# A change to a kernel

A Trainium2 kernel in raw Bass. Each change is traced through the code before it is run; then its result is given, and at the end why.

## The inputs

From the reference program:

~~~python
D_MODEL = 1024
BATCH = 1
SEQ = 256
DEPTH = 2
GRID_W = 64
CTX_LEN = 256
DIFF_HEADS = D_MODEL // 256
DIFF_QK_DIM = 64
DIFF_V_DIM = 2 * DIFF_QK_DIM
DIFF_WIDTH = DIFF_HEADS * DIFF_V_DIM
GLA_HEADS = D_MODEL // 256
GLA_DK = 64
GLA_DV = 128
GLA_WIDTH = GLA_HEADS * GLA_DV
GLA_GATE_RANK = 16
GLA_GATE_NORMALIZER = 16.0
GLA_CHUNK = 64
MIX_WIDTH = DIFF_WIDTH + GLA_WIDTH
Q_BLOCK = 128
ROPE_THETA = 10000.0
D_FF = 2816
N_EXPERTS = 8
TOP_K = 2
N_DENSE = (DEPTH + 1) // 2
N_MOE = DEPTH // 2
N_MOD = 6
EPS = 1e-6
IN_SIZES = (2 * DIFF_HEADS * DIFF_QK_DIM, 2 * DIFF_HEADS * DIFF_QK_DIM, DIFF_WIDTH, GLA_HEADS * GLA_DK, GLA_HEADS * GLA_DK, GLA_WIDTH, GLA_WIDTH, 2 * GLA_GATE_RANK)
IN_OFFSETS = tuple(int(o) for o in np.cumsum(IN_SIZES)[:-1])
N_IN = int(sum(IN_SIZES))
kernel_name = 'hybrid_diffattn_gla_moe_dit_block'
_drawn_inputs = setup_inputs
def setup_inputs(seed: int = 0) -> dict:
    key = jax.random.key(seed)
    ks = jax.random.split(key, 24)
    f32 = jnp.float32
    nrm = lambda k, shape, s: jax.random.normal(k, shape, f32) * s
    gain = lambda k, shape: 1.0 + 0.02 * jax.random.normal(k, shape, f32)
    return {
        'x': nrm(ks[0], (BATCH, SEQ, D_MODEL), 1.0),
        'c': nrm(ks[1], (BATCH, D_MODEL), 1.0),
        'ctx': nrm(ks[2], (BATCH, CTX_LEN, D_MODEL), 1.0),
        'c_ctx': nrm(ks[3], (D_MODEL,), 1.0),
        'w_mod': nrm(ks[4], (DEPTH, D_MODEL, N_MOD * D_MODEL), 0.5 * D_MODEL ** -0.5),
        'b_mod': nrm(ks[5], (DEPTH, N_MOD * D_MODEL), 0.02),
        'g_pre_mix': gain(ks[6], (DEPTH, D_MODEL)),
        'g_post_mix': gain(ks[7], (DEPTH, D_MODEL)),
        'g_pre_ffn': gain(ks[8], (DEPTH, D_MODEL)),
        'g_post_ffn': gain(ks[9], (DEPTH, D_MODEL)),
        'w_in': nrm(ks[10], (DEPTH, D_MODEL, N_IN), D_MODEL ** -0.5),
        'gla_gate_w2': nrm(ks[11], (DEPTH, 2, GLA_GATE_RANK, GLA_HEADS * GLA_DK), GLA_GATE_RANK ** -0.5),
        'gla_gate_b': nrm(ks[12], (DEPTH, 2, GLA_HEADS * GLA_DK), 0.1),
        'diff_lambda': nrm(ks[13], (DEPTH, 4, DIFF_QK_DIM), 0.1),
        'diff_subln': gain(ks[14], (DEPTH, DIFF_V_DIM)),
        'gla_onorm': gain(ks[15], (DEPTH, GLA_DV)),
        'w_out': nrm(ks[16], (DEPTH, MIX_WIDTH, D_MODEL), MIX_WIDTH ** -0.5),
        'ffn_w1': nrm(ks[17], (N_DENSE, D_MODEL, D_FF), D_MODEL ** -0.5),
        'ffn_w3': nrm(ks[18], (N_DENSE, D_MODEL, D_FF), D_MODEL ** -0.5),
        'ffn_w2': nrm(ks[19], (N_DENSE, D_FF, D_MODEL), D_FF ** -0.5),
        'router': nrm(ks[20], (N_MOE, D_MODEL, N_EXPERTS), D_MODEL ** -0.5),
        'moe_w1': nrm(ks[21], (N_MOE, N_EXPERTS, D_MODEL, D_FF), D_MODEL ** -0.5),
        'moe_w3': nrm(ks[22], (N_MOE, N_EXPERTS, D_MODEL, D_FF), D_MODEL ** -0.5),
        'moe_w2': nrm(ks[23], (N_MOE, N_EXPERTS, D_FF, D_MODEL), D_FF ** -0.5),
    }
def setup_inputs(seed=0):
    import zlib
    import numpy as np
    out = dict(_drawn_inputs(seed))
    spreads = {}
    factors = {'g_pre_mix': 3.208,
     'g_post_mix': 4.336,
     'g_post_ffn': 5.976,
     'diff_lambda': 2.978,
     'diff_subln': 4.358,
     'gla_onorm': 3.93}
    for name, (base, spread) in spreads.items():
        noise = np.random.default_rng([zlib.crc32(name.encode()), seed]).standard_normal(out[name].shape)
        drawn = base * np.exp(spread * noise) if base else spread * noise
        out[name] = __import__('jax').numpy.asarray(drawn.astype(out[name].dtype))
    for name, factor in factors.items():
        out[name] = (out[name] * factor).astype(out[name].dtype)
    return out
~~~

## The kernel

This version passes the check below. Parts that the changes do not touch are left out, as marked.

~~~python
from contextlib import ExitStack
import concourse.bass as bass
from concourse import mybir
F32 = mybir.dt.float32
F32R = mybir.dt.float32r
I32 = mybir.dt.int32
ACT = mybir.ActivationFunctionType
ALU = mybir.AluOpType
X_AXIS = mybir.AxisListType.X
P = 128
D_MODEL, CTX, LAT, DEPTH = 1024, 256, 256, 2
T = CTX + LAT
TILES = T // P
KT = D_MODEL // P
HEADS, QK, VD = 4, 64, 128
WIDTH = HEADS * VD
RANK = 16
CHUNK = 64
D_FF = 2816
FT = D_FF // P
EXPERTS = 8
N_MOD = 6
GRID_W = 64
ROPE_THETA = 10000.0
EPS = 1e-6
LAM_INIT = (0.2, 0.35550906759096937)
UNIT = 2048
RING = 3
MOD_A = 2 * D_MODEL // 256
MOD_UNITS = N_MOD * D_MODEL // 256
IN_F, IN_K = 6, 6
OUT_UNITS = D_MODEL // 256
UP_UNITS, DOWN_UNITS = FT, FT // 2
FC = D_FF // 256
EXPERT_UNITS = 3 * FC
# ... lines 36 to 51 left out
U, N_UNITS = unit_numbers()
C_IDENT, C_TRI, C_UPPER, C_ONES, C_PERM, C_IOTA = 0, 128, 384, 512, 640, 768
C_SELB, C_SELC, C_EPS, C_DESC, N_CONST = 1024, 1280, 1282, 1283, 1296
V_C, V_CC = 0, 8
V_LAYER, V_STRIDE = 16, 66
V_GPM, V_GPF, V_SUB, V_ON, V_BMOD = 0, 8, 16, 17, 18
N_COLS = V_LAYER + DEPTH * V_STRIDE + 4
def token_tiles(l, stage):
    return range(TILES) if l == 0 or stage == "mix" else range(CTX // P, TILES)
def mod_steps(part):
    units = range(MOD_A) if part == "a" else range(MOD_A, MOD_UNITS)
    for j in units:
        yield "mod", j
        if j > units[0]:
            yield "modx", j - 1
    yield "modx", units[-1]
def is_gate(j):
    return (j // 4) in (2, 5)
def chunk_order(d):
    n = CTX // CHUNK
    return list(range(2 * n)) if d == 0 else list(range(n))[::-1] + list(range(n, 2 * n))[::-1]
# ... lines 73 to 85 left out
STEPS = expert_steps()
def attn_items(l):
    return [(h, t) for t in token_tiles(l, "out") for h in range(HEADS)]
def gla_items(l):
    return [(h, t) for t in token_tiles(l, "out") for h in range(HEADS)]
def psum_jobs():
    out = []
    for l in range(DEPTH):
# ... lines 94 to 125 left out
        else:
            out += [("H2", q) for q in range(4)] + [("LG",), ("POS",)]
    return {key: n for n, key in enumerate(out)}
JOBS = psum_jobs()
BANKS = 8
BASE = 16512
A_RAW, A_HI, A_LO = 0, 6144, 12288
A_X = 18432
A_ACTT = 22528
A_GATE = 30720
A_V, A_GV, A_GG, A_GQ, A_GK = 34816, 36864, 38912, 40960, 41984
A_GL, A_GT, A_OD, A_GLRT = 43008, 45056, 47104, 49152
A_CONST = 49664
A_COLS = A_CONST + N_CONST
A_WSM = A_COLS + N_COLS
A_GW2 = A_WSM + 576
A_AM = A_GW2 + 512
A_STAT = A_AM + 512
A_ROUTE = A_OD + 1024
A_AT, A_ATS, A_SIL = A_V, 46080, 48128
def release_points():
    at = {}
    for l in range(DEPTH):
        for j in range(MOD_UNITS):
            at[(U["mod_a", l] + j) if j < MOD_A else (U["mod_b", l] + j - MOD_A)] = ("job", JOBS["mod", l, j])
        for u in range(IN_F):
            at[U["in", l] + u] = ("job", JOBS["F", l, 2 * u + 1])
        for u in range(IN_K):
            at[U["in", l] + IN_F + u] = ("job", JOBS["K", l, u, 1])
        for u in range(OUT_UNITS):
            at[U["out", l] + u] = ("job", JOBS["Y", l, u, 1 if l == 0 else 0])
    for j in range(UP_UNITS):
        at[U["up", 0] + j] = ("job", JOBS["GU", 0, j, 1])
    for i in range(DOWN_UNITS):
        at[U["down", 0] + i] = ("tile", 2 * i + 1) if i < DOWN_UNITS - 1 else ("job", JOBS["D", 0, TILES - 1, 1])
    return at
RELEASE = release_points()
PASSES = ((0, 0), (0, 1), (1, 0))
def n_keys(t):
    return CTX if t < CTX // P else T
TURN_BANK = 3
def up_bank(c, tau):
    return c % 2 if tau == 0 else 2
def build(nc, ctx, units, x_in, ctx_in, const_in, cols_in, wsm_in, gw2_in, lam_in, rope_in, aux_in, out):
    def at(name, offset, shape, dt=F32):
        size = 1
        for s in shape[1:]:
            size *= s
        return nc.alloc_sbuf_tensor_at(name, shape, dt, offset=BASE + 4 * offset)
    stat_at = [A_STAT]
    def stat(name, n, dt=F32):
        here = stat_at[0]
        stat_at[0] += -(-n // 8) * 8
        return at(name, here, [P, n], dt)
    raw = at("raw", A_RAW, [P, RING, UNIT])
    w_hi = at("w_hi", A_HI, [P, RING, UNIT], F32R)
    w_lo = at("w_lo", A_LO, [P, RING, UNIT], F32R)
    X = at("X", A_X, [P, TILES, D_MODEL])
    act_hi = at("act_hi", A_ACTT, [P, KT, T], F32R)
    act_lo = at("act_lo", A_ACTT + 4096, [P, KT, T], F32R)
# ... lines 186 to 202 left out
    GT = at("GT", A_GT, [P, 4, T])
# ... lines 204 to 215 left out
    c_cols = at("c_cols", A_GL + 3072, [P, KT, P], F32R)
    lam_in_sb = at("lam_in_sb", A_GL, [P, DEPTH, 2, 2, QK])
    lam_prod = at("lam_prod", A_GL + 512, [P, DEPTH, 2, QK])
    mod_row = at("mod_row", A_OD, [4, 2, 256])
    mod_row_b = at("mod_row_b", A_GQ, [4, 2, 256])
# ... lines 221 to 253 left out
    row_max, neg_max, row_sum, row_inv = (at(n, stat_at[0] + 8 * i, [P, 2, 2]) for i, n in
                                          enumerate(("row_max", "neg_max", "row_sum", "row_inv")))
# ... lines 256 to 261 left out
    psum = nc.alloc_psum_tensor("psum", [P, BANKS, 512], F32)
# ... lines 263 to 266 left out
    def sem(name):
        if name not in sems:
            sems[name] = nc.alloc_semaphore(name)
        return sems[name]
    loaded, x_loaded, rope_loaded, gw2_loaded, aux_loaded, stored = (
        sem(n) for n in ("loaded", "x_loaded", "rope_loaded", "gw2_loaded", "aux_loaded", "stored"))
    arrived = [sem(f"arrived{s}") for s in range(RING)]
    hi_ready, lo_ready, units_used = sem("hi_ready"), sem("lo_ready"), sem("units_used")
    filled = sem("filled")
    emptied = [sem(f"emptied{b}") for b in range(BANKS)]
    def bank(key):
        return psum[:, JOBS[key] % BANKS, :]
    def wait_filled(eng, key):
        eng.wait_ge(filled, JOBS[key] + 1)
    def wait_copied(eng, key):
        eng.wait_ge(emptied[JOBS[key] % BANKS], JOBS[key] // BANKS + 1)
    def wait_emptied(pe, key):
        if JOBS[key] >= BANKS:
            pe.wait_ge(emptied[JOBS[key] % BANKS], JOBS[key] // BANKS)
    def wait_released(eng, n):
        kind, count = RELEASE[n]
        eng.wait_ge(filled if kind == "job" else sem("down_tiles"), count + 1)
    def esem(name, tau):
        return sem(f"e_{name}{tau}")
    def wait_expert_unit_used(eng, e, m):
        before = m < 0
        m %= EXPERT_UNITS
        for c, here in enumerate(STEPS):
            for name, unit, chunk in (("half", here.get("up", (-1,))[0], c), ("up", here.get("up", (-1,))[-1], c),
                                      ("down", here.get("down", -1), c - 2)):
                if unit == m:
                    for tau in range(2):
                        eng.wait_ge(esem(name, tau), (e + (0 if before else 1)) * FC + (chunk + 1))
    def both(eng, many, work, signals):
        work(0)
        with eng.If(many):
            work(1)
            eng.nop()
        with eng.Else():
            for name, count in signals:
                eng.sem_inc(esem(name, 1), count)
    rt = stat("rt", 12)
    assert BASE + 4 * stat_at[0] <= nc.sbuf_usable_end, stat_at[0]
    weights, acts = (w_hi, w_lo), (act_hi, act_lo)
    y_mix_of, y_ffn_of, y_moe_of = (lambda t: y_mix[:, t, :]), (lambda t: y_ffn[:, t, :]), (lambda t: y_moe[:, t - 2, :])
    block = ctx.enter_context(nc.Block())
    @block.sync
    def _(sp):
        def load(slot, n):
            sp.dma_start(raw[:, slot, :], units[bass.ds(n, 1)].rearrange("a p n -> (a p) n")).then_inc(arrived[slot], 16)
        for n in range(RING):
            load(n, n)
        rounds = N_UNITS // RING
        with sp.Fori(1, rounds) as i:
            for s in range(RING):
                sp.wait_ge(lo_ready, i * RING + (s - RING + 1))
                load(s, i * RING + s)
        for n in range(rounds * RING, N_UNITS):
            sp.wait_ge(lo_ready, n - RING + 1)
            load(n % RING, n)
        sp.wait_ge(sem("x_ffn1"), 2)
# ... lines 328 to 335 left out
        for l in range(DEPTH):
            pool.wait_ge(sem("lam_ready") if l == 0 else sem("x_ffn0"), 1 if l == 0 else TILES)
            pool.memset(c_cols[:, :, :].bitcast(F32), 0.0).then_inc(sem("c_zero"), 1)
            pool.wait_ge(filled, JOBS["T", l, "mix", 0] + 1)
            pool.dma_start(rope[:, :, :], rope_in).then_inc(rope_loaded, 16)
            if l == 1:
                pool.wait_ge(filled, JOBS["Z", 0, TILES - 1] + 1)
            pool.dma_start(gw2[:, :], gw2_in[l]).then_inc(gw2_loaded, 16)
            pool.wait_ge(sem(f"gexp{l}"), 16)
            pool.memset(c_cols[:, :, :].bitcast(F32), 0.0).then_inc(sem("c_zero"), 1)
            pool.wait_ge(sem(f"merged{l}"), 2)
            pool.dma_start(aux[:, :, :], aux_in[l]).then_inc(aux_loaded, 16)
    @block.scalar
    def _(act):
        split = [0]
        def split_upto(n):
            while split[0] <= min(n, U["moe", 1] - 1):
                i = split[0]
                act.wait_ge(arrived[i % RING], 16 * (i // RING + 1))
                if i >= RING:
                    wait_released(act, i - RING)
                act.activation(w_hi[:, i % RING, :], raw[:, i % RING, :], ACT.Copy).then_inc(hi_ready, 1)
                split[0] += 1
        def copy_out(key, dst, src, scale=1.0):
            wait_filled(act, key)
            act.activation(dst, src, ACT.Copy, scale=scale).then_inc(emptied[JOBS[key] % BANKS], 1)
        for dst, src in ((const, const_in), (cols, cols_in), (wsm, wsm_in)):
            act.dma_start(dst[:, :], src).then_inc(loaded, 16)
        act.dma_start(lam_in_sb[:, :, :, :, :].rearrange("p a b c d -> p (a b c d)"),
                      lam_in.to_broadcast([P, DEPTH * 4 * QK])).then_inc(loaded, 16)
        for i, src in enumerate((ctx_in, x_in)):
            act.dma_start(X[:, 2 * i:2 * i + 2, :],
                          src.rearrange("(t p) d -> p t d", p=P)).then_inc(x_loaded, 16)
        act.wait_ge(loaded, 64)
        act.activation(c_act[:, :], cols[:, 0:16], ACT.Silu).then_inc(sem("c_act"), 1)
        act.wait_ge(sem("lam_sum"), 1)
        act.activation(lam_exp[:, :], lam_sum[:, :], ACT.Exp).then_inc(sem("lam_exp"), 1)
        def modulation(l, part):
            u0 = U[f"mod_{part}", l] - (0 if part == "a" else MOD_A)
            n = 2 * l + (part == "b")
            act.wait_ge(sem("c_act"), 1)
            act.wait_ge(sem("c_zero"), n + 1)
            for i in range(2):
                act.activation(c_cols[:, :, 2 * i], c_act[:, 8 * i:8 * i + 8], ACT.Copy).then_inc(sem("c_hi"), 1)
            row = mod_row if part == "a" else mod_row_b
            for kind, j in mod_steps(part):
                if kind == "mod":
                    split_upto(u0 + j + 2)
                    if not is_gate(j):
                        if j - 2 >= (0 if part == "a" else MOD_A):
                            wait_filled(act, ("modx", l, j - 2))
                        copy_out(("mod", l, j), row[:, j % 2, :], bank(("mod", l, j))[0:4, 0:256])
# ... lines 388 to 391 left out
        def mean_square(name, l, stage, tiles, src, junk, wait):
            done = sem(f"{name}_{stage}{l}")
            for n, t in enumerate(tiles):
                wait(n)
                if n:
                    act.wait_ge(done, n)
                act.activation(junk(t), src(t), ACT.Square, accum_out=ssq[:, t:t + 1]).then_inc(done, 1)
            act.wait_ge(done, len(tiles))
            act.activation(std[:, tiles[0]:TILES], ssq[:, tiles[0]:TILES], ACT.Sqrt, bias=eps,
                           scale=1.0 / D_MODEL).then_inc(done, 1)
        def norm(l, stage):
            tiles = token_tiles(l, stage)
            source, count = {("mix", 0): (x_loaded, 32), ("mix", 1): (sem("x_ffn0"), TILES),
                             ("ffn", 0): (sem("x_mix0"), TILES), ("ffn", 1): (sem("x_mix1"), 2)}[stage, l]
            mean_square("norm", l, stage, tiles, lambda t: X[:, t, :], lambda t: xn[:, t, :],
                        lambda n: act.wait_ge(source, count))
        def halves(l, stage):
            return (0, 1) if l == 0 or stage == "mix" else (1,)
        def modulated(l, stage):
            w = 0 if stage == "mix" else 1
            act.wait_ge(sem(f"scale{l}"), 4 * (w + 1))
            for k in range(KT):
# ... lines 414 to 423 left out
                if len(sides) == 2:
                    wait_copied(act, key)
                    act.activation(act_hi[:, k, :], hf[:, k % RING, :], ACT.Copy).then_inc(sem(f"act_hi_{stage}{l}"), 1)
        def in_projection(l):
            act.activation(glr_hi[:, :, :], wsm[:, l * 256:(l + 1) * 256].rearrange("p (k n) -> p k n", n=32),
                           ACT.Copy).then_inc(sem(f"glr_hi{l}"), 1)
            for u in range(IN_F):
                split_upto(U["in", l] + u + 2)
                for f in (2 * u, 2 * u + 1):
                    dst = (qT[:, f, :] if f < 4 else kT[:, f - 4, :] if f < 8 else
                           gqT[:, f - 8, :] if f < 10 else gkT[:, f - 10, :])
                    copy_out(("F", l, f), dst, bank(("F", l, f)), QK ** -0.5 if f in (8, 9) else 1.0)
            for u in range(IN_K):
                split_upto(U["in", l] + IN_F + u + 2)
# ... lines 438 to 442 left out
        def attention(l):
            items = attn_items(l)
            n = len(items)
            for i in range(n + 2):
                if i < n:
                    b, keys = i % 2, n_keys(items[i][1])
                    act.wait_ge(sem(f"neg_max{l}"), i + 1)
                    if i >= 2:
                        wait_filled(act, ("PT", l, i - 2))
# ... lines 452 to 470 left out
        def head_std(l, dst, src, last):
            t0 = 4 * token_tiles(l, "out")[0]
            wait_copied(act, last)
            act.activation(dst[:, t0:16], src[:, t0:16], ACT.Sqrt, bias=eps, scale=1.0 / VD).then_inc(sem(f"head_std{l}"), 1)
# ... lines 475 to 510 left out
        def merged(l):
            lo = token_tiles(l, "out")[0] * P
            for f in range(KT):
                key = ("MT", l, f)
                wait_filled(act, key)
                if f >= RING:
                    act.wait_ge(sem(f"act_lo_out{l}"), f - RING + 1)
                gain = sub_gain[:, l:l + 1] if f < 4 else cols[:, V_LAYER + l * V_STRIDE + V_ON:][:, 0:1]
                act.activation(hf[:, f % RING, lo:T], bank(key)[:, lo:T], ACT.Copy, scale=gain).then_inc(
                    emptied[JOBS[key] % BANKS], 1)
                wait_copied(act, key)
                act.activation(act_hi[:, f, lo:T], hf[:, f % RING, lo:T], ACT.Copy).then_inc(sem(f"act_hi_out{l}"), 1)
        def out_projection(l):
            for u in range(OUT_UNITS):
                split_upto(U["out", l] + u + 2)
                for g in range(2 if l == 0 else 1):
                    key, t = ("Y", l, u, g), 2 * g if l == 0 else 2
                    copy_out(key, y_mix[:, t:t + 2, u * 256:(u + 1) * 256], bank(key).rearrange("p (t n) -> p t n", t=2))
            act.wait_ge(sem(f"act_lo_out{l}"), KT)
            mean_square("post", l, "mix", token_tiles(l, "out"), y_mix_of, lambda t: y_junk[:, :],
                        lambda n: wait_copied(act, key))
        def dense_ffn():
# ... lines 533 to 539 left out
            for f in range(FT):
# ... lines 541 to 543 left out
                if f >= 2:
                    act.wait_ge(sem("down_tiles"), f - 1)
                act.activation(ffn_hi[:, f % 2, :], ffnT[:, f, :], ACT.Copy).then_inc(sem("ffn_hi"), 1)
            for t in range(TILES):
                for h in range(2):
# ... lines 549 to 563 left out
            out_projection(l)
            norm(l, "ffn")
            modulated(l, "ffn")
            if l == 0:
                dense_ffn()
        for q in range(4):
            key = ("H2", q)
            wait_filled(act, key)
            act.activation(h2_hi[:, q // 2, (q % 2) * 512:(q % 2 + 1) * 512], bank(key), ACT.Copy).then_inc(sem("h2_hi"), 1)
        act.wait_ge(sem("top_gap"), 1)
        act.activation(rt[:, 4:6], rt[:, 4:6], ACT.Exp).then_inc(sem("top_exp"), 1)
        wait_copied(act, ("POS",))
        with act.Fori(0, EXPERTS) as e:
            many = act.value_load(counts_i[0:1, bass.ds(e, 1)], min_val=0, max_val=LAT) > P
            split_m = [0]
            def split_expert(m_max):
                while split_m[0] <= min(m_max, EXPERT_UNITS - 1):
                    m = split_m[0]
                    n = U["moe", 1] + m
                    act.wait_ge(arrived[n % RING], e * (16 * EXPERT_UNITS // RING) + 16 * (n // RING + 1))
                    wait_expert_unit_used(act, e, m - RING)
                    act.activation(w_hi[:, n % RING, :], raw[:, n % RING, :], ACT.Copy).then_inc(hi_ready, 1)
                    split_m[0] += 1
            def gathered(tau):
                for b in range(2):
                    act.wait_ge(esem("gather", tau), e * 4 + (b + 1))
                    act.activation(xt_hi[:, 4 * b:4 * b + 4, tau, :], psum[:, 4 + b, :].rearrange("p (k n) -> p k n", n=P),
                                   ACT.Copy).then_inc(esem("xt_hi", tau), 1)
            def silu(c, tau):
                act.wait_ge(esem("up", tau), (e + 1) * FC + (c + 1))
                if c:
                    act.wait_ge(esem("act", tau), e * FC + c)
                act.activation(e_sil[:, tau, :], psum[:, up_bank(c, tau), 0:256], ACT.Silu).then_inc(esem("sil", tau), 1)
            def turned(c, tau):
                act.wait_ge(esem("turn", tau), e * FC + (c + 1))
                if c >= 2:
                    act.wait_ge(esem("down", tau), (e + 1) * FC + (c - 1))
                act.activation(eT_hi[:, tau, c % 2, :], psum[:, TURN_BANK, 0:256], ACT.Copy).then_inc(esem("eT_hi", tau), 1)
            def scattered(tau):
                act.wait_ge(esem("selT", tau), e + 1)
                act.activation(selT[:, :, :], psum[:, TURN_BANK, 0:256].rearrange("p (t n) -> p t n", t=2),
                               ACT.Copy).then_inc(esem("selT_copy", tau), 1)
                act.wait_ge(esem("down", tau), (e + 2) * FC)
                if tau:
                    act.wait_ge(esem("scatter", 0), (e + 1) * 4)
                for h in range(2):
                    act.activation(ey_hi[:, h * 512:(h + 1) * 512], psum[:, 4 + 2 * tau + h, :], ACT.Copy).then_inc(
                        esem("ey_hi", tau), 1)
            split_expert(2)
            both(act, many, gathered, [("xt_hi", 2)])
            for c in range(FC + 2):
                here = STEPS[c]
                if "up" in here:
                    split_expert(here["up"][1] + 2)
                    both(act, many, lambda tau: silu(c, tau), [("sil", 1)])
                else:
                    split_expert(EXPERT_UNITS - 1)
                if 1 <= c <= FC:
                    both(act, many, lambda tau: turned(c - 1, tau), [("eT_hi", 1)])
            both(act, many, scattered, [("selT_copy", 1), ("ey_hi", 2)])
        for tau in range(2):
            act.wait_ge(esem("added", tau), EXPERTS * 4 + 1)
        mean_square("post", 1, "ffn", (2, 3), y_moe_of, lambda t: y_junk[:, :], lambda n: None)
    @block.vector
    def _(dve):
        steps = [0]
        def link(ins):
            steps[0] += 1
            ins.then_inc(sem("dve_step"), 1)
            dve.wait_ge(sem("dve_step"), steps[0])
        split = [0]
        def split_upto(n):
            while split[0] <= min(n, U["moe", 1] - 1):
                i = split[0]
                dve.wait_ge(hi_ready, i + 1)
                dve.tensor_tensor(w_lo[:, i % RING, :], raw[:, i % RING, :], w_hi[:, i % RING, :].bitcast(F32),
                                  ALU.subtract).then_inc(lo_ready, 1)
                split[0] += 1
        def empties(ins, key):
            ins.then_inc(emptied[JOBS[key] % BANKS], 1)
        dve.wait_ge(loaded, 64)
        link(dve.tensor_tensor(lam_prod[:, :, :, :], lam_in_sb[:, :, :, 0, :], lam_in_sb[:, :, :, 1, :], ALU.mult))
        dve.tensor_reduce(lam_sum[:, :], lam_prod[:, :, :, :].rearrange("p a b d -> p (a b) d"), X_AXIS,
                          ALU.add).then_inc(sem("lam_sum"), 1)
        dve.wait_ge(sem("lam_exp"), 1)
        for l in range(DEPTH):
            dve.scalar_tensor_tensor(neg_lam[:, l:l + 1], lam_exp[:, 2 * l + 1:2 * l + 2], LAM_INIT[l],
                                     lam_exp[:, 2 * l:2 * l + 1], ALU.subtract, ALU.subtract)
            ins = dve.tensor_scalar(sub_gain[:, l:l + 1], cols[:, V_LAYER + l * V_STRIDE + V_SUB:][:, 0:1],
                                    1.0 - LAM_INIT[l], None, ALU.mult)
        ins.then_inc(sem("lam_ready"), 1)
        def modulation(l, part):
            u0 = U[f"mod_{part}", l] - (0 if part == "a" else MOD_A)
            n = 2 * l + (part == "b")
            dve.wait_ge(sem("c_hi"), 2 * n + 2)
            for i in range(2):
                dve.tensor_tensor(c_cols[:, :, 2 * i + 1], c_act[:, 8 * i:8 * i + 8],
                                  c_cols[:, :, 2 * i].bitcast(F32), ALU.subtract).then_inc(sem("c_lo"), 1)
            for kind, j in mod_steps(part):
                key = (kind, l, j)
                c0 = (j % 4) * 256
                if kind == "mod":
                    split_upto(u0 + j + 2)
                    if is_gate(j):
# ... lines 668 to 676 left out
                        dve.tensor_tensor(mod_row_b[:, j % 2, :], mod_row_b[:, j % 2, :], aux[:, 1, c0:c0 + 256],
                                          ALU.mult).then_inc(sem(f"gate_row{l}"), 1)
                elif not is_gate(j):
                    w, s, k = (0 if j < 12 else 1), (j // 4) % 3, 2 * (j % 4)
# ... lines 681 to 686 left out
                    if s == 1:
                        gain = cols[:, base + (V_GPM if w == 0 else V_GPF) + k:][:, 0:2].unsqueeze(2).to_broadcast([P, 2, 2])
                        wait_copied(dve, key)
                        dve.scalar_tensor_tensor(dst, dst, 1.0, gain, ALU.add, ALU.mult).then_inc(sem(f"scale{l}"), 1)
        def norm(l, stage):
            tiles = token_tiles(l, stage)
            dve.wait_ge(sem(f"norm_{stage}{l}"), len(tiles) + 1)
            link(dve.reciprocal(rstd[:, tiles[0]:TILES], std[:, tiles[0]:TILES]))
            for t in tiles:
                dve.tensor_scalar(xn[:, t, :], X[:, t, :], rstd[:, t:t + 1], None, ALU.mult).then_inc(
                    sem(f"xn_{stage}{l}"), 1)
        def low_parts(l, stage, lo):
            for k in range(KT):
                dve.wait_ge(sem(f"act_hi_{stage}{l}"), k + 1)
                dve.tensor_tensor(act_lo[:, k, lo:T], hf[:, k % RING, lo:T], act_hi[:, k, lo:T].bitcast(F32),
                                  ALU.subtract).then_inc(sem(f"act_lo_{stage}{l}"), 1)
        def in_projection(l):
            dve.wait_ge(sem(f"glr_hi{l}"), 1)
            dve.tensor_tensor(glr_lo[:, :, :], wsm[:, l * 256:(l + 1) * 256].rearrange("p (k n) -> p k n", n=32),
                              glr_hi[:, :, :].bitcast(F32), ALU.subtract).then_inc(sem(f"glr_lo{l}"), 1)
            split_upto(U["mod_b", l] - 1)
            key = ("glrT", l)
            wait_filled(dve, key)
            empties(dve.tensor_copy(glrT[0:32, :], bank(key)[0:32, :]), key)
        def rotate(l):
            cos, sin = (rope[:, i:i + 1, :].to_broadcast([P, 2, LAT]) for i in range(2))
            dve.wait_ge(rope_loaded, 16 * (l + 1))
            for b in range(4):
                key = ("rope", l, b)
                dst = (qT if b < 2 else kT)[:, 2 * (b % 2):2 * (b % 2) + 2, CTX:T]
                wait_filled(dve, key)
                empties(dve.tensor_tensor(rope_tmp[:, :, :], bank(key).rearrange("p (h n) -> p h n", h=2), sin,
                                          ALU.mult), key)
                link(dve.tensor_tensor(dst, dst, cos, ALU.mult))
                wait_copied(dve, key)
                dve.tensor_tensor(dst, dst, rope_tmp[:, :, :], ALU.add).then_inc(sem(f"roped{l}"), 1)
                dve.wait_ge(sem(f"roped{l}"), b + 1)
        def attention(l):
            items = attn_items(l)
            n = len(items)
            for i in range(n + 1):
                if i < n:
                    b, keys = i % 2, n_keys(items[i][1])
                    for j in range(2):
                        wait_filled(dve, ("S", l, i, j))
                        ins = dve.tensor_reduce(row_max[:, b, j:j + 1], bank(("S", l, i, j))[:, 0:keys], X_AXIS, ALU.max)
                    link(ins)
                    dve.tensor_scalar(neg_max[:, b, :], row_max[:, b, :], -QK ** -0.5, None, ALU.mult).then_inc(
                        sem(f"neg_max{l}"), 1)
                if i >= 1:
                    b, keys = (i - 1) % 2, n_keys(items[i - 1][1])
                    for j in range(2):
                        wait_copied(dve, ("S", l, i - 1, j))
                    link(dve.reciprocal(row_inv[:, b, :], row_sum[:, b, :]))
                    link(dve.tensor_scalar(row_inv[:, b, 1:2], row_inv[:, b, 1:2], neg_lam[:, l:l + 1], None, ALU.mult))
                    link(dve.tensor_scalar(probs[:, b, 1, 0:keys], probs[:, b, 1, 0:keys], row_inv[:, b, 1:2], None,
                                           ALU.mult))
                    dve.scalar_tensor_tensor(probs[:, b, 0, 0:keys], probs[:, b, 0, 0:keys], row_inv[:, b, 0:1],
                                             probs[:, b, 1, 0:keys], ALU.mult, ALU.add).then_inc(sem(f"probs{l}"), 1)
            heads_normed(l, od, od_std, od_rstd, 1)
        def heads_normed(l, dst, s, r, count):
            t0 = token_tiles(l, "out")[0]
            dve.wait_ge(sem(f"head_std{l}"), count)
            link(dve.reciprocal(r[:, 4 * t0:16], s[:, 4 * t0:16]))
            part = dst[:, t0:TILES, :].rearrange("p t (h n) -> p (t h) n", n=P)
            dve.tensor_tensor(part, part, r[:, 4 * t0:16].unsqueeze(2).to_broadcast([P, 16 - 4 * t0, P]),
                              ALU.mult).then_inc(sem(f"merged{l}"), 1)
        def gla(l):
            wait_copied(dve, ("O", l, len(attn_items(l)) - 1))
            for t in range(TILES):
                key = ("Z", l, t)
                dve.wait_ge(sem(f"zabs{l}"), t + 1)
                empties(dve.tensor_scalar(gl[:, t, :], bank(key), 0.0, None, ALU.min), key)
            for t in range(TILES):
                wait_copied(dve, ("Z", l, t))
                dve.wait_ge(sem(f"gate_log{l}"), TILES + t + 1)
                dve.tensor_tensor(gl[:, t, :], gl[:, t, :], zabs[:, t, :], ALU.subtract).then_inc(sem(f"gl{l}"), 1)
            last_of, mid_of = (CHUNK - 1, 0), (CHUNK // 2 - 1, CHUNK // 2)
            view = lambda a: a.rearrange("p (c n) -> p c n", n=CHUNK)
            for dp in range(4):
                d = dp // 2
                wait_copied(dve, ("G", l, dp))
                g = view(GT[:, dp, :])
                at_chunk = lambda i: g[:, :, i:i + 1].to_broadcast([P, T // CHUNK, CHUNK])
                dve.tensor_tensor(view(gexp[:, 0, dp, :]), g, at_chunk(mid_of[d]), ALU.subtract).then_inc(sem(f"gsub{l}"), 1)
                dve.tensor_tensor(view(gexp[:, 2, dp, :]), at_chunk(last_of[d]), g, ALU.subtract).then_inc(sem(f"gsub{l}"), 1)
            for dp in range(4):
                d, pair = divmod(dp, 2)
                dve.wait_ge(sem(f"gexp{l}"), 4 * dp + 4)
                link(dve.tensor_copy(decay[:, dp, :], view(gexp[:, 3, dp, :])[:, :, last_of[d]]))
                for kind, other in ((2, gkT), (0, gqT), (1, gkT), (3, gqT)):
                    dve.tensor_tensor(gexp[:, kind, dp, :], gexp[:, kind, dp, :], other[:, pair, :],
                                      ALU.mult).then_inc(sem(f"gmul{l}"), 1)
            for dp in range(4):
                order = chunk_order(dp // 2)
                for n in range(7):
# ... lines 783 to 789 left out
                    else:
                        ins = dve.scalar_tensor_tensor(states[:, dp, after, :], states[:, dp, here, :],
                                                       decay[:, dp, here:here + 1], ds, ALU.mult, ALU.add)
                    if n in (5, 6):
                        empties(ins, key)
                        wait_copied(dve, key)
                    else:
                        link(ins)
            for i, (h, t) in enumerate(gla_items(l)):
                key = ("M", l, i)
                wait_filled(dve, key)
# ... lines 801 to 810 left out
            wait_copied(dve, ("OG", l, len(gla_items(l)) - 1))
            link(dve.tensor_tensor(og[:, t0:TILES, :], og[:, t0:TILES, :], gg[:, t0:TILES, :], ALU.mult))
            heads_normed(l, og, og_std, og_rstd, 2)
        def residual(l, stage, y):
            tiles = token_tiles(l, "out")
            dve.wait_ge(sem(f"post_{stage}{l}"), len(tiles) + 1)
            link(dve.reciprocal(rstd[:, tiles[0]:TILES], std[:, tiles[0]:TILES]))
            w = 0 if stage == "mix" else 1
            for j in range(8, 12) if w == 0 else range(20, 24):
                wait_copied(dve, ("modx", l, j))
            for t in tiles:
                link(dve.scalar_tensor_tensor(y(t), y(t), rstd[:, t:t + 1],
                                              gate[:, w, 0 if t < 2 else 1, :], ALU.mult, ALU.mult))
                dve.tensor_tensor(X[:, t, :], X[:, t, :], y(t), ALU.add).then_inc(sem(f"x_{stage}{l}"), 1)
        def dense_ffn():
            for j in range(UP_UNITS):
                split_upto(U["up", 0] + j + 2)
                wait_copied(dve, ("GU", 0, j, 0))
                key = ("GU", 0, j, 1)
                wait_filled(dve, key)
                empties(dve.tensor_tensor(ffnT[:, j, :], ffn_sil[:, j % 2, :], bank(key), ALU.mult), key)
            for f in range(FT):
                split_upto(U["down", 0] + f // 2 + 1)
                dve.wait_ge(sem("ffn_hi"), f + 1)
                dve.tensor_tensor(ffn_lo[:, f % 2, :], ffnT[:, f, :], ffn_hi[:, f % 2, :].bitcast(F32),
                                  ALU.subtract).then_inc(sem("ffn_lo"), 1)
        for l in range(DEPTH):
            split_upto(U["mod_a", l] + 2)
# ... lines 839 to 855 left out
        for q in range(4):
            key = ("H2", q)
            part = slice((q % 2) * 512, (q % 2 + 1) * 512)
            dve.wait_ge(sem("h2_hi"), q + 1)
            empties(dve.tensor_tensor(h2_lo[:, q // 2, part], bank(key), h2_hi[:, q // 2, part].bitcast(F32),
                                      ALU.subtract), key)
        link(dve.memset(y_moe[:, :, :], 0.0))
        field = lambda i: route[:, :, i, :]
        two = lambda i: rt[:, 2 * i:2 * i + 2]
        wide = lambda a: a.unsqueeze(2).to_broadcast([P, 2, EXPERTS])
        LOGIT, FIRST, SECOND, TAKEN, POSITION, WEIGHT = range(6)
# ... lines 867 to 870 left out
        wait_copied(dve, key)
        for n, pick in enumerate((FIRST, SECOND)):
            link(dve.tensor_reduce(two(n), field(LOGIT), X_AXIS, ALU.max))
            link(dve.tensor_tensor(field(pick), field(LOGIT), wide(two(n)), ALU.is_equal))
            link(dve.tensor_tensor(field(pick), field(pick), descending, ALU.mult))
            link(dve.tensor_reduce(two(3), field(pick), X_AXIS, ALU.max))
            link(dve.tensor_tensor(field(pick), field(pick), wide(two(3)), ALU.is_equal))
            if n == 0:
                link(dve.scalar_tensor_tensor(field(LOGIT), field(FIRST), -3.0e38, field(LOGIT), ALU.mult, ALU.add))
        dve.tensor_tensor(two(2), two(1), two(0), ALU.subtract).then_inc(sem("top_gap"), 1)
        dve.tensor_tensor(field(TAKEN), field(FIRST), field(SECOND), ALU.add).then_inc(sem("taken"), 1)
        dve.wait_ge(sem("top_exp"), 1)
        link(dve.tensor_scalar(two(4), two(2), 1.0, None, ALU.add))
        link(dve.reciprocal(two(4), two(4)))
        link(dve.tensor_tensor(two(5), two(4), two(2), ALU.mult))
        link(dve.tensor_tensor(field(FIRST), field(FIRST), wide(two(4)), ALU.mult))
        link(dve.tensor_tensor(field(SECOND), field(SECOND), wide(two(5)), ALU.mult))
        link(dve.tensor_tensor(field(WEIGHT), field(FIRST), field(SECOND), ALU.add))
        key = ("POS",)
        wait_filled(dve, key)
        dve.tensor_copy(field(POSITION), bank(key)[:, 0:2 * EXPERTS].rearrange("p (t e) -> p t e", t=2))
        empties(dve.tensor_copy(counts_i[:, :], bank(key)[:, 2 * EXPERTS:3 * EXPERTS]), key)
        wait_copied(dve, key)
        for tau in range(2):
            dve.sem_inc(esem("added", tau), 1)
        with dve.Fori(0, EXPERTS) as e:
            many = dve.value_load(counts_i[0:1, bass.ds(e, 1)], min_val=0, max_val=LAT) > P
            split_m = [0]
            def split_expert(m_max):
                while split_m[0] <= min(m_max, EXPERT_UNITS - 1):
                    n = U["moe", 1] + split_m[0]
                    dve.wait_ge(hi_ready, e * EXPERT_UNITS + (n + 1))
                    dve.tensor_tensor(w_lo[:, n % RING, :], raw[:, n % RING, :], w_hi[:, n % RING, :].bitcast(F32),
                                      ALU.subtract).then_inc(lo_ready, 1)
                    split_m[0] += 1
            def gathered(tau):
                for b in range(2):
                    dve.wait_ge(esem("gather", tau), e * 4 + (b + 3))
                    dve.tensor_copy(xt_lo[:, 4 * b:4 * b + 4, tau, :],
                                    psum[:, 6 + b, :].rearrange("p (k n) -> p k n", n=P)).then_inc(esem("xt_lo", tau), 1)
            def product(c, tau):
                dve.wait_ge(esem("sil", tau), e * FC + (c + 1))
                if c >= 2:
                    dve.wait_ge(esem("turn", tau), e * FC + (c - 1))
                dve.tensor_tensor(e_act[:, tau, c % 2, :], e_sil[:, tau, :], psum[:, up_bank(c, tau), 256:512],
                                  ALU.mult).then_inc(esem("act", tau), 1)
            def turned(c, tau):
                dve.wait_ge(esem("eT_hi", tau), e * FC + (c + 1))
                dve.tensor_tensor(eT_lo[:, tau, c % 2, :], psum[:, TURN_BANK, 0:256],
                                  eT_hi[:, tau, c % 2, :].bitcast(F32), ALU.subtract).then_inc(esem("eT_lo", tau), 1)
            def scattered(tau):
                for h in range(2):
                    dve.wait_ge(esem("ey_hi", tau), e * 2 + (h + 1))
                    part = slice(h * 512, (h + 1) * 512)
                    dve.tensor_tensor(ey_lo[:, part], psum[:, 4 + 2 * tau + h, :], ey_hi[:, part].bitcast(F32),
                                      ALU.subtract).then_inc(esem("ey_lo", tau), 1)
                for n in range(4):
                    tt, part = n // 2, slice((n % 2) * 512, (n % 2 + 1) * 512)
                    dve.wait_ge(esem("scatter", tau), e * 4 + (n + 1))
                    if tau:
                        dve.wait_ge(esem("added", 0), e * 4 + (n + 2))
                    dve.scalar_tensor_tensor(y_moe[:, tt, part], psum[:, n % 2, :], e_cols[:, 3 * tt + 2:3 * tt + 3],
                                             y_moe[:, tt, part], ALU.mult, ALU.add).then_inc(esem("added", tau), 1)
            for tau in range(2):
                dve.wait_ge(esem("added", tau), e * 4 + 1)
# ... lines 936 to 938 left out
            for tt in range(2):
                dve.tensor_scalar(sel[:, tt, :], const[:, C_IOTA:C_IOTA + 2 * P], e_cols[:, 3 * tt + 1:3 * tt + 2],
                                  e_cols[:, 3 * tt:3 * tt + 1], ALU.is_equal, ALU.mult).then_inc(sem("sel"), 1)
            split_expert(2)
            both(dve, many, gathered, [("xt_lo", 2)])
            for c in range(FC + 2):
# ... lines 945 to 948 left out
                else:
                    split_expert(EXPERT_UNITS - 1)
                if 1 <= c <= FC:
                    both(dve, many, lambda tau: turned(c - 1, tau), [("eT_lo", 1)])
# ... lines 953 to 957 left out
    def _(pe):
        pe.wait_ge(loaded, 64)
        def three(dst, lhs, rhs, first, last):
            for n, (a, b) in enumerate(PASSES):
                ins = pe.matmul(dst, lhs(a), rhs(b), start=first and n == 0, stop=last and n == 2)
            return ins
        def unit(n):
            pe.wait_ge(lo_ready, n + 1)
            return n % RING
        def modulation(l, part):
            u0 = U[f"mod_{part}", l] - (0 if part == "a" else MOD_A)
            row = mod_row if part == "a" else mod_row_b
            pe.wait_ge(sem("c_lo"), 2 * (2 * l + (part == "b")) + 2)
            gates = 0
            for kind, j in mod_steps(part):
                key = (kind, l, j)
                if kind == "mod":
# ... lines 975 to 994 left out
        def turn(l, stage):
            tiles = token_tiles(l, stage)
            pe.wait_ge(sem(f"xn_{stage}{l}"), len(tiles))
            for k in range(KT):
                key = ("T", l, stage, k)
                wait_emptied(pe, key)
                for t in tiles:
                    ins = pe.transpose(bank(key)[:, t * P:(t + 1) * P], xn[:, t, k * P:(k + 1) * P], ident)
                ins.then_inc(filled, 1)
# ... lines 1004 to 1039 left out
        def rotate(l):
            for b in range(4):
                key = ("rope", l, b)
                src = qT if b < 2 else kT
                wait_emptied(pe, key)
                for i in range(2):
                    h = 2 * (b % 2) + i
                    wait_copied(pe, ("F", l, h + (0 if b < 2 else 4)))
                    ins = pe.matmul(bank(key)[:, i * 256:(i + 1) * 256], const[:, C_PERM:C_PERM + P], src[:, h, CTX:T],
                                    start=True, stop=True)
                ins.then_inc(filled, 1)
# ... lines 1051 to 1083 left out
        def gla(l):
# ... lines 1085 to 1123 left out
            for i in range(len(items) + 1):
# ... lines 1125 to 1134 left out
                if i >= 1:
# ... lines 1136 to 1139 left out
                    if i == 1:
                        for dp in range(4):
                            for half in range(2):
                                wait_copied(pe, ("DS", l, dp, half))
                    wait_emptied(pe, key)
                    for d in range(2):
# ... lines 1146 to 1244 left out
        with pe.Fori(0, EXPERTS) as e:
            many = pe.value_load(counts_i[0:1, bass.ds(e, 1)], min_val=0, max_val=LAT) > P
            def eunit(m):
                n = U["moe", 1] + m
                pe.wait_ge(lo_ready, e * EXPERT_UNITS + (n + 1))
                return n % RING
            def gather(tau):
                if tau:
                    pe.wait_ge(esem("xt_hi", 0), e * 2 + 2)
                    pe.wait_ge(esem("xt_lo", 0), e * 2 + 2)
                for n in range(4):
                    src = (h2_hi, h2_lo)[n // 2]
                    for k in range(4):
                        kk = 4 * (n % 2) + k
                        for tt in range(2):
                            ins = pe.matmul(psum[:, 4 + n, k * P:(k + 1) * P], src[:, tt, kk * P:(kk + 1) * P],
                                            sel[:, tt, tau * P:(tau + 1) * P], start=tt == 0, stop=tt == 1)
                    ins.then_inc(esem("gather", tau), 1)
            def up(c, half, s, tau):
                if half == 0:
                    if c == 0:
# ... lines 1266 to 1274 left out
                for kk in range(4):
                    k = 4 * half + kk
                    ins = three(psum[:, up_bank(c, tau), :], lambda a: (xt_hi, xt_lo)[a][:, k, tau, :],
                                lambda b: weights[b][:, s, kk * 512:(kk + 1) * 512], k == 0, k == KT - 1)
                ins.then_inc(esem(("half", "up")[half], tau), 1)
            def turned(c, tau):
                pe.wait_ge(esem("act", tau), e * FC + (c + 1))
                if tau:
                    pe.wait_ge(esem("eT_lo", 0), e * FC + (c + 1))
                elif c:
                    for i in range(2):
                        pe.wait_ge(esem("eT_lo", i), e * FC + c)
                for j in range(2):
                    ins = pe.transpose(psum[:, TURN_BANK, j * P:(j + 1) * P], e_act[:, tau, c % 2, j * P:(j + 1) * P], ident)
                ins.then_inc(esem("turn", tau), 1)
            def down(c, s, tau):
                pe.wait_ge(esem("eT_lo", tau), e * FC + (c + 1))
                for j in range(2):
                    for h in range(2):
                        ins = three(psum[:, 4 + 2 * tau + h, :],
                                    lambda a: (eT_hi, eT_lo)[a][:, tau, c % 2, j * P:(j + 1) * P],
                                    lambda b: weights[b][:, s, j * D_MODEL + h * 512:j * D_MODEL + (h + 1) * 512],
                                    c == 0 and j == 0, c == FC - 1 and j == 1)
                ins.then_inc(esem("down", tau), 1)
# ... lines 1299 to 1354 left out
def rope_constants():
    import numpy as np
    n_freq = QK // 4
    inv = (np.float32(ROPE_THETA) ** (-np.arange(n_freq, dtype=np.float32) / np.float32(n_freq))).astype(np.float32)
    token, feature = np.arange(LAT), np.arange(P)
    place = np.where((feature[:, None] % QK) < QK // 2, token // GRID_W, token % GRID_W).astype(np.float32)
    angle = place * inv[feature % n_freq][:, None]
    sign = np.where(feature % 32 < 16, -1.0, 1.0).astype(np.float32)[:, None]
    return np.ascontiguousarray(np.stack([np.cos(angle), np.sin(angle) * sign], 1).astype(np.float32))
# ... lines 1364 to 1366 left out
    def by_rows(w):
        return w.reshape(KT, P, 256).transpose(1, 0, 2).reshape(P, UNIT)
    units = np.empty((N_UNITS, P, UNIT), np.float32)
    n = 0
    def put(w):
        nonlocal n
        units[n] = w
        n += 1
# ... lines 1375 to 1427 left out
def kernel(**inputs):
    import concourse.bacc as bacc
    from concourse.bass_utils import run_bass_kernel_spmd as run
    arrays = pack(inputs)
    nc = bacc.Bacc("TRN2", target_bir_lowering=False, num_devices=1)
    args = {k: nc.dram_tensor(k, x.shape, F32, kind="ExternalInput").ap() for k, x in arrays.items()}
    out = nc.dram_tensor("out", (1, LAT, D_MODEL), F32, kind="ExternalOutput").ap()
    with ExitStack() as ctx:
        build(nc, ctx, *(args[k] for k in ("units", "x_in", "ctx_in", "const_in", "cols_in", "wsm_in", "gw2_in",
                                           "lam_in", "rope_in", "aux_in")), out)
    return run(nc, [arrays], core_ids=[0]).results[0]["out"]
~~~

## The check

Each version is built for the chip and then run in the instruction-level simulator with its race detector on. The run must end, and the outputs must be finite and agree with the reference within bounds. A version can fail by a data race, a semaphore race, a deadlock, NaN or inf, wrong values, a read of memory that it has not written, or a refusal by the build. The simulator fills memory that was never written with NaN and refuses most reads of bytes that still belong to an earlier tile.

## Change 1, to the kernel above

~~~diff
--- before.py
+++ after.py
@@ -161,6 +161,7 @@
     return at
 RELEASE = release_points()
 PASSES = ((0, 0), (0, 1), (1, 0))
+HALVES = (slice(0, UNIT // 2), slice(UNIT // 2, UNIT))
 def n_keys(t):
     return CTX if t < CTX // P else T
 TURN_BANK = 3
@@ -354,7 +355,8 @@
                 act.wait_ge(arrived[i % RING], 16 * (i // RING + 1))
                 if i >= RING:
                     wait_released(act, i - RING)
-                act.activation(w_hi[:, i % RING, :], raw[:, i % RING, :], ACT.Copy).then_inc(hi_ready, 1)
+                for part in HALVES:
+                    act.activation(w_hi[:, i % RING, part], raw[:, i % RING, part], ACT.Copy).then_inc(hi_ready, 1)
                 split[0] += 1
         def copy_out(key, dst, src, scale=1.0):
             wait_filled(act, key)
@@ -582,7 +584,8 @@
                     n = U["moe", 1] + m
                     act.wait_ge(arrived[n % RING], e * (16 * EXPERT_UNITS // RING) + 16 * (n // RING + 1))
                     wait_expert_unit_used(act, e, m - RING)
-                    act.activation(w_hi[:, n % RING, :], raw[:, n % RING, :], ACT.Copy).then_inc(hi_ready, 1)
+                    for part in HALVES:
+                        act.activation(w_hi[:, n % RING, part], raw[:, n % RING, part], ACT.Copy).then_inc(hi_ready, 1)
                     split_m[0] += 1
             def gathered(tau):
                 for b in range(2):
@@ -635,9 +638,11 @@
         def split_upto(n):
             while split[0] <= min(n, U["moe", 1] - 1):
                 i = split[0]
-                dve.wait_ge(hi_ready, i + 1)
-                dve.tensor_tensor(w_lo[:, i % RING, :], raw[:, i % RING, :], w_hi[:, i % RING, :].bitcast(F32),
-                                  ALU.subtract).then_inc(lo_ready, 1)
+                for n, part in enumerate(HALVES):
+                    dve.wait_ge(hi_ready, 2 * i + n + 1)
+                    ins = dve.tensor_tensor(w_lo[:, i % RING, part], raw[:, i % RING, part],
+                                            w_hi[:, i % RING, part].bitcast(F32), ALU.subtract)
+                ins.then_inc(lo_ready, 1)
                 split[0] += 1
         def empties(ins, key):
             ins.then_inc(emptied[JOBS[key] % BANKS], 1)
@@ -725,14 +730,6 @@
             items = attn_items(l)
             n = len(items)
             for i in range(n + 1):
-                if i < n:
-                    b, keys = i % 2, n_keys(items[i][1])
-                    for j in range(2):
-                        wait_filled(dve, ("S", l, i, j))
-                        ins = dve.tensor_reduce(row_max[:, b, j:j + 1], bank(("S", l, i, j))[:, 0:keys], X_AXIS, ALU.max)
-                    link(ins)
-                    dve.tensor_scalar(neg_max[:, b, :], row_max[:, b, :], -QK ** -0.5, None, ALU.mult).then_inc(
-                        sem(f"neg_max{l}"), 1)
                 if i >= 1:
                     b, keys = (i - 1) % 2, n_keys(items[i - 1][1])
                     for j in range(2):
@@ -743,6 +740,14 @@
                                            ALU.mult))
                     dve.scalar_tensor_tensor(probs[:, b, 0, 0:keys], probs[:, b, 0, 0:keys], row_inv[:, b, 0:1],
                                              probs[:, b, 1, 0:keys], ALU.mult, ALU.add).then_inc(sem(f"probs{l}"), 1)
+                if i < n:
+                    b, keys = i % 2, n_keys(items[i][1])
+                    for j in range(2):
+                        wait_filled(dve, ("S", l, i, j))
+                        ins = dve.tensor_reduce(row_max[:, b, j:j + 1], bank(("S", l, i, j))[:, 0:keys], X_AXIS, ALU.max)
+                    link(ins)
+                    dve.tensor_scalar(neg_max[:, b, :], row_max[:, b, :], -QK ** -0.5, None, ALU.mult).then_inc(
+                        sem(f"neg_max{l}"), 1)
             heads_normed(l, od, od_std, od_rstd, 1)
         def heads_normed(l, dst, s, r, count):
             t0 = token_tiles(l, "out")[0]
@@ -899,9 +904,11 @@
             def split_expert(m_max):
                 while split_m[0] <= min(m_max, EXPERT_UNITS - 1):
                     n = U["moe", 1] + split_m[0]
-                    dve.wait_ge(hi_ready, e * EXPERT_UNITS + (n + 1))
-                    dve.tensor_tensor(w_lo[:, n % RING, :], raw[:, n % RING, :], w_hi[:, n % RING, :].bitcast(F32),
-                                      ALU.subtract).then_inc(lo_ready, 1)
+                    for i, part in enumerate(HALVES):
+                        dve.wait_ge(hi_ready, e * (2 * EXPERT_UNITS) + (2 * n + i + 1))
+                        ins = dve.tensor_tensor(w_lo[:, n % RING, part], raw[:, n % RING, part],
+                                                w_hi[:, n % RING, part].bitcast(F32), ALU.subtract)
+                    ins.then_inc(lo_ready, 1)
                     split_m[0] += 1
             def gathered(tau):
                 for b in range(2):
~~~

### Trace

1. The hunks, in order.
- Hunk 1 adds the module constant `HALVES`, two slices of 1024 columns each over `UNIT` = 2048.
- Hunk 2, ACT `split_upto`: the copy `raw` to `w_hi` becomes two copies, each with `then_inc(hi_ready, 1)`.
- Hunk 3, ACT `split_expert`: the same split.
- Hunk 4, DVE `split_upto`: two subtractions into `w_lo`, waits `2 * i + n + 1` on `hi_ready`, one `lo_ready` increment on the second, and a new loop `for n, part in enumerate(HALVES)`.
- Hunks 5 and 6, DVE `attention`: the `row_max`/`neg_max` block moves behind the `row_inv`/`probs` block.
- Hunk 7, DVE `split_expert`: two subtractions, waits `e * (2 * EXPERT_UNITS) + (2 * n + i + 1)`, one `lo_ready` increment.

2. `HALVES` covers 0:1024 and 1024:2048, so all columns of a slot are written exactly once. SBUF operands, dtypes and start partitions are as before. Nothing is allocated.

3. ACT `split_upto(n)`: the inner loop binds only `part`, so `n` and `i` keep their values. Unit 0 raises `hi_ready` to 1 then 2; unit 1 to 3 and 4; unit 10 to 21 and 22. The slot guard `wait_released(act, i - RING)` stands in front of both halves, so the second half needs no guard of its own.

4. Do the DVE thresholds match? Unit 0 waits for 1 then 2, unit 10 for 21 then 22. One engine, ACT, produces all of them, and its queue is strict FIFO. Each value therefore names one half. The only printed readers of `hi_ready` are the two DVE splitters, both rescaled.

5. Is one `lo_ready` increment on the second subtraction enough for PE? PE reads both halves after `pe.wait_ge(lo_ready, n + 1)`. The Trainium skill's PSUM page describes the VectorE queue as strict FIFO, and its VectorE page adds that the next op does not start until the pipe empties, with the warning that this does not make a same-engine read-after-write safe. The two subtractions share no bytes and neither reads the other's result, so that warning does not bite. The second subtraction runs behind the first, and `lo_ready` keeps one count per unit, as SP's `sp.wait_ge(lo_ready, i * RING + (s - RING + 1))` requires.

6. Names in the DVE splitter. The function is `def split_upto(n):` and its loop test is `while split[0] <= min(n, U["moe", 1] - 1):`. The new inner loop is `for n, part in enumerate(HALVES):`. Is the parameter overwritten? Yes: both are the same local. After any unit, `n` is 1, and the test is read again with `min(1, ...)`.

7. First trips by hand, taking `U["mod_a", 0]` = 0 (the body of `unit_numbers` is left out). `split_upto(U["mod_a", l] + 2)` asks for units 0 to 2.
- `split[0]` = 0: unit 0 is split, `n` = 1, `split[0]` = 1.
- 1 <= 1: unit 1 is split, `split[0]` = 2.
- 2 <= 1 is false. Unit 2 is not split, and `lo_ready` = 2.
From then on every call splits at most one unit, because `split[0]` is above 1.

8. Does that stall the first modulation? Step `mod` 0 calls `split_upto(0 + 0 + 2)`: 2 <= 2, unit 2 is split, `lo_ready` = 3. Step `mod` 1 asks for 3 and gets it. Each later step asks for one more. At j = 7 the request is 9, unit 9 is split, and `lo_ready` = 10. Calls that advance by one unit absorb the fault here, so modulation a gets through.

9. The next printed request is in DVE `in_projection`: `split_upto(U["mod_b", l] - 1)`. The input projection has `IN_F` + `IN_K` = 12 units. ACT walks them one at a time (`split_upto(U["in", l] + u + 2)`), but DVE has only this one call. With `in` at units 8 to 19 and `mod_b` at 20, as the expression implies, it must split 10 to 19. It now splits unit 10, sets `n` = 1 and returns. `lo_ready` = 11.

10. Who needs the rest? PE's `unit(n)` is `pe.wait_ge(lo_ready, n + 1)`. Unit 11 needs `lo_ready` >= 12, and carries F jobs 6 and 7 (`("F", l, 2 * u + 1)` at `U["in", l] + u`, u = 3). DVE `rotate` at b = 3 waits `wait_filled(dve, ("rope", l, 3))`. PE fills that job only after `wait_copied(pe, ("F", l, h + 4))` for h = 2 and 3, which are F 6 and F 7. If DVE reaches `rotate` directly, DVE waits on PE and PE waits on `lo_ready` 12, which only DVE raises.

11. Could another DVE call close the gap first? The order of DVE stages (lines 839 to 855) is left out, so modulation b may come between. Its calls `split_upto(u0 + j + 2)` for j = 8, 9, ... each bring one unit: 11, 12, and so on. The need at `mod` 8 is unit 20 itself, while DVE has split only up to 11 there. j = 8 to 11 are gates (`is_gate`), whose rows DVE itself handles inside that step (partly left out: 668 to 676; the printed part multiplies `mod_row_b` for a gate). Even if no gate step waited, 16 calls give `lo_ready` = 27, against units up to 35 for modulation b. Its s == 1 steps at j = 16 to 19 wait in the printed line `wait_copied(dve, key)` for `modx` jobs of those units. By `modx` 16, DVE has made calls for j = 8 to 17, so units 11 to 20 are split, while `mod` 16 needs unit 28. That blocks as well.

12. Do the other engines offer a way out? ACT's splitter is intact, but it only raises `hi_ready`. SP's load of unit n waits `lo_ready` >= n - 2, so at `lo_ready` = 11 it loads no further than unit 13. Nothing but DVE increments `lo_ready`, and every wait is a lower bound on a count that no longer rises. No early read follows: PE, SP and ACT all hold.

13. The attention move. Trip 0: `neg_max` for item 0. Trip 1: `wait_copied` for S of item 0, whose ACT copies need `neg_max` >= 1, already given; then `probs`, then `neg_max` for item 1. Middle trip 5: item 4's copies need `neg_max` >= 5, given on trip 4. Last trip i = n: `probs` only. In the printed ACT lines, `wait_filled(act, ("PT", l, i - 2))` needs `probs` of i - 2, issued on trip i - 1, earlier still. Both blocks carry all their waits and links with them, and reuse of `neg_max[b]` is now ordered more strongly. The left-out parts of ACT and PE `attention` are not judged, but no cycle shows in print.

14. DVE `split_expert(m_max)`: the test uses `m_max` and `split_m[0]`; the inner loop binds `i` and `part`, and `n` is recomputed each trip. For e = 0, m = 0 the wait is 2n + 1 then 2n + 2. For e = 7, m = 32 it is 14 * 33 + 2n + 2, which equals twice the units produced. ACT's expert loop adds two per unit, so this closes.

15. Weighing. The halves, their thresholds and the attention move hold. The overwritten parameter of DVE `split_upto` is certain on every schedule, since it is fixed while the program is traced. It cuts the ten-unit call in the layer-0 input projection to one unit. PE then waits for `lo_ready` that DVE never raises, and DVE waits for a job of PE. The only uncertainty is an unseen extra call among the left-out lines. The forecast is a deadlock in layer 0, around the input projection, with no data race or wrong value before it.

Verdict before the run: it deadlocks (chance of passing: 3 in 100).

### Result

The version deadlocked.

~~~text
DeadlockException: Deadlock detected!
simulate(): machine quiescent with 11 timeline(s) still parked — deadlock:
  Core 0: PE waits for DVE, DVE waits for PE.
  The program has branches, so an instruction said to be still to come may never run.
  Core 0: PE is stuck at I-5187 (EventSemaphore, just before kernel.py:969): lo_ready (Sem110) is 11 and must be >= 12. DVE I-2545 (TensorTensor, kernel.py:643) would add 1, but comes 2 instructions after I-2541, where DVE is stuck; 122 more instructions would add to it.
  Core 0: DVE is stuck at I-2541 (TensorCopy, kernel.py:715): filled (Sem112) is 30 and must be >= 50. PE I-5218 (Matmult, kernel.py:969) would add 1, but comes 24 instructions after I-5187, where PE is stuck; 427 more instructions would add to it.
  Core 0: PL is stuck at I-199 (Memset, kernel.py:346): gexp0 (Sem125) is 0 and must be >= 16. ACT I-653 (Activation, kernel.py:495) would add 1, but comes 177 instructions after I-376, where ACT is stuck; 15 more instructions would add to it.
  Core 0: SP is stuck at I-
~~~

## Trying a fix

Step 6 found this fault and step 9 its place: PE needs `lo_ready` 12 but finds 11, and DVE waits at `filled` 30 for 50. The cut message changes nothing. The inner loop of DVE `split_upto` must leave `n` alone; the expert splitters already do.

~~~diff
--- before.py
+++ after.py
@@ -639,6 +639,6 @@
             while split[0] <= min(n, U["moe", 1] - 1):
                 i = split[0]
-                for n, part in enumerate(HALVES):
-                    dve.wait_ge(hi_ready, 2 * i + n + 1)
+                for half, part in enumerate(HALVES):
+                    dve.wait_ge(hi_ready, 2 * i + half + 1)
                     ins = dve.tensor_tensor(w_lo[:, i % RING, part], raw[:, i % RING, part],
                                             w_hi[:, i % RING, part].bitcast(F32), ALU.subtract)
~~~

With `half` as the loop name, `n` keeps the requested unit and the one call in `in_projection` again splits units 10 to 19. The thresholds on `hi_ready` keep their values, 2i + 1 and 2i + 2, and `lo_ready` still counts units. No memory is added. What remains is what the deadlock hid: the moved attention block against left-out ACT and PE lines, and the doubled `hi_ready` count in the expert loop. Both balance in the printed code, so a pass is expected. Chance of passing: 88 in 100.

The patched version passed the check.

The run confirms the cause: with `half` as the loop name the patched version passes in the simulator, and it was not run on a chip. The patch cures the fault, adds no wait and gives up no part of the change. The printed code shows no other place with this slip. No run tested the attention move or the halves alone, so the passing run proves neither by itself.

## Why change 1 failed

A Python `for` rebinds a parameter of the same name, and the outer `while` reads the new value. The rule comes from the code: the limit is lost while the program is traced, so the emitted streams contain the cyclic wait. A chip would hang on the same semaphores (not run). Before the change the loop body bound only `i`, which protected the limit.

The trace in hindsight. The trace's forecast of a deadlock was right. Steps 6 to 9 decided it, and the message's count of `lo_ready` bears out the assumed start at unit 0.

Step 10 is false in the DVE half of its cycle: "DVE `rotate` at b = 3 waits". DVE stops earlier, at the printed `wait_filled(dve, key)` for `("glrT", l)`, directly after the short split call.

Step 5 gives "the next op does not start until the pipe empties" without its limit: the Trainium skill's VectorE page adds that a next op which is not held starts earlier. Its finding rests on the FIFO queue and on neither half reading the other's result, and the patched version keeps the single `lo_ready` increment, so it stands for the simulator.

Step 11 rested on the left-out stage order. The glrT wait makes its modulation b calls unreachable. The patched version keeps the halves and the attention move and passes with both, which bears out steps 4, 13 and 14 for the simulator.

To carry over. When a loop is added to a function, check that no new loop variable reuses a name whose old value is still read afterwards, such as a parameter tested by an outer `while`. Then run by hand each call that must advance by several units, not only the first, and read the wait that follows it. Here the first such call also fell short, and later calls made it good.
